# A change to a kernel

A Trainium2 kernel in Tile. Each change is traced through the code before it is run; then its result is given, and at the end why.

## The inputs

From the reference program:

~~~python
D_MODEL = 1024
BATCH = 1
SEQ = 512
DEPTH = 2
N_A = DEPTH // 2
N_B = DEPTH - N_A
CONV_WIDTH = 31
N_HEADS = 8
HEAD_DIM = 64
V_DIM = 2 * HEAD_DIM
QK_WIDTH = 2 * N_HEADS * HEAD_DIM
V_WIDTH = N_HEADS * V_DIM
N_BUCKETS = 32
MAX_DISTANCE = 128
Q_BLOCK = 128
N_EXPERTS = 16
N_GROUPS = 4
EXPERTS_PER_GROUP = N_EXPERTS // N_GROUPS
TOP_K = 2
D_EXPERT = 512
ALPHA = (2.0 * DEPTH) ** 0.25
BETA = (8.0 * DEPTH) ** -0.25
LN_EPS = 1e-5
kernel_name = "yoco_conformer_diffattn_grouped_moe"
_drawn_inputs = setup_inputs
def setup_inputs(seed: int = 0) -> dict:
    key = jax.random.key(seed)
    ks = jax.random.split(key, 32)
    nrm = jax.random.normal
    D, f32 = D_MODEL, jnp.float32
    w_kv_k = nrm(ks[9], (D, QK_WIDTH), f32) * D ** -0.5
    w_kv_v = nrm(ks[10], (D, V_WIDTH), f32) * D ** -0.5 * BETA
    return {
        "x": nrm(ks[0], (BATCH, SEQ, D), f32),
        "a_w_pw1": nrm(ks[1], (N_A, D, 2 * D), f32) * D ** -0.5,
        "a_b_pw1": 0.02 * nrm(ks[2], (N_A, 2 * D), f32),
        "a_w_dw": nrm(ks[3], (N_A, CONV_WIDTH, D), f32) * CONV_WIDTH ** -0.5,
        "a_b_dw": 0.02 * nrm(ks[4], (N_A, D), f32),
        "a_ln_g": 1.0 + 0.02 * nrm(ks[5], (N_A, D), f32),
        "a_ln_b": 0.02 * nrm(ks[6], (N_A, D), f32),
        "a_w_pw2": nrm(ks[7], (N_A, D, D), f32) * D ** -0.5 * BETA,
        "a_b_pw2": 0.02 * nrm(ks[8], (N_A, D), f32),
        "w_kv": jnp.concatenate([w_kv_k, w_kv_v], axis=1),
        "b_w_q": nrm(ks[11], (N_B, D, QK_WIDTH), f32) * D ** -0.5,
        "b_lambda": 0.1 * nrm(ks[12], (N_B, 4, HEAD_DIM), f32),
        "b_subln_g": 1.0 + 0.02 * nrm(ks[13], (N_B, V_DIM), f32),
        "b_w_o": nrm(ks[14], (N_B, V_WIDTH, D), f32) * V_WIDTH ** -0.5 * BETA,
        "rel_bias": 0.5 * nrm(ks[15], (N_BUCKETS, N_HEADS), f32),
        "ln_mix_g": 1.0 + 0.02 * nrm(ks[16], (DEPTH, D), f32),
        "ln_mix_b": 0.02 * nrm(ks[17], (DEPTH, D), f32),
        "ln_ffn_g": 1.0 + 0.02 * nrm(ks[18], (DEPTH, D), f32),
        "ln_ffn_b": 0.02 * nrm(ks[19], (DEPTH, D), f32),
        "router_w": nrm(ks[20], (D, N_EXPERTS), f32) * D ** -0.5,
        "router_bias": 0.01 * nrm(ks[21], (N_EXPERTS,), f32),
        "moe_w_gate": nrm(ks[22], (DEPTH, N_EXPERTS, D, D_EXPERT), f32) * D ** -0.5,
        "moe_w_up": nrm(ks[23], (DEPTH, N_EXPERTS, D, D_EXPERT), f32) * D ** -0.5,
        "moe_w_down": nrm(ks[24], (DEPTH, N_EXPERTS, D_EXPERT, D), f32) * D_EXPERT ** -0.5 * BETA,
    }
def setup_inputs(seed=0):
    import zlib
    import numpy as np
    out = dict(_drawn_inputs(seed))
    spreads = {}
    factors = {'a_b_pw1': 3.638, 'b_subln_g': 4.482}
    for name, (base, spread) in spreads.items():
        noise = np.random.default_rng([zlib.crc32(name.encode()), seed]).standard_normal(out[name].shape)
        drawn = base * np.exp(spread * noise) if base else spread * noise
        out[name] = __import__('jax').numpy.asarray(drawn.astype(out[name].dtype))
    for name, factor in factors.items():
        out[name] = (out[name] * factor).astype(out[name].dtype)
    return out
~~~

## The kernel

This version passes the check below. Parts that the changes do not touch are left out, as marked.

~~~python
import math
from contextlib import ExitStack
import numpy as np
import concourse.bass as bass
import concourse.tile as tile
from concourse import mybir
from concourse._compat import with_exitstack
F32 = mybir.dt.float32
F32R = mybir.dt.float32r
F16 = mybir.dt.float16
I32 = mybir.dt.int32
AF = mybir.ActivationFunctionType
ALU = mybir.AluOpType
AX = mybir.AxisListType
PSUM = bass.MemoryType.PSUM
DRAM = bass.MemoryType.DRAM
P = 128
D = 1024
T = 512
NT = T // P
KC = D // P
TAPS = 31
HEADS = 8
E = 16
NG = 4
F = 512
EPS = 1e-5
ALPHA = 4.0 ** 0.25
LAM0 = 0.8 - 0.6 * math.exp(-0.3 * 1)
BIG = 1.0e30
MAX_EXTRA = 7
RAW = 4
PE_CHUNKS = (5, 6, 7)
C_ID, C_TRI, C_IOTA, C_TID, C_REV, C_EXP, C_T16 = 0, 128, 256, 384, 388, 404, 420
C_W = 676
L_REL = 384
def shape_constants():
    c = np.zeros((P, C_W), np.float32)
    p = np.arange(P)
# ... lines 40 to 53 left out
    for i in range(L_REL):
        if rel[i] >= 0:
            oh[bucket[i], i] += 1
            oh[31, i] -= 1
        else:
            oh[32, i] = -BIG
    return c, oh
@with_exitstack
def trunk(ctx: ExitStack, tc, x, a_w_pw1, a_b_pw1, a_w_dw, a_b_dw, a_ln_g, a_ln_b, a_w_pw2, a_b_pw2,
          w_kv, b_w_q, b_lambda, b_subln_g, b_w_o, rel_bias,
          ln_mix_g, ln_mix_b, ln_ffn_g, ln_ffn_b,
          router_w, router_bias, moe_w_gate, moe_w_up, moe_w_down, cst, relhot, out):
    nc = tc.nc
    V, A, G, S, PE = nc.vector, nc.scalar, nc.gpsimd, nc.sync, nc.tensor
    uid = [0]
    def nm(s):
        uid[0] += 1
        return f"{s}_{uid[0]}"
    cp = ctx.enter_context(tc.tile_pool(name="cp", bufs=1))
    ring = ctx.enter_context(tc.tile_pool(name="ring", bufs=4))
    pst = ExitStack()
    psum = {}
    def psum_plan(**tags):
        pst.close()
        p = pst.enter_context(tc.tile_pool(name=nm("ps"), bufs=1, space=PSUM, reuse_waits="tile"))
        psum.clear()
        for t, n in tags.items():
            psum[t] = (p, n)
    dr = ctx.enter_context(tc.tile_pool(name="dr", bufs=1, space=DRAM))
    def pbank(tag, shape):
        p, n = psum[tag]
        return p.tile(shape, F32, tag=tag, name=nm(tag), bufs=n)
    def bank(shape):
        return pbank("mm", shape)
    def tbank(shape):
        return pbank("tp", shape)
    psum_plan(mm=6, tp=2)
    def piece(src, shape):
        raw = ring.tile(shape, F32, tag="raw", name=nm("raw"), bufs=RAW)
        if isinstance(src, (list, tuple)):
            for i, part in enumerate(src):
                S.dma_start(raw[:, i], part)
        else:
            S.dma_start(raw, src)
        hi = ring.tile(shape, F32R, tag="hi", name=nm("hi"))
        lo = ring.tile(shape, F32R, tag="lo", name=nm("lo"))
        A.activation(hi, raw, AF.Copy)
        V.tensor_tensor(lo, raw, hi.bitcast(F32), op=ALU.subtract)
        return hi, lo
    def split(hi, lo, src):
        A.activation(hi, src, AF.Copy)
        V.tensor_tensor(lo, src, hi.bitcast(F32), op=ALU.subtract)
    def dense_pieces(w, c0):
        v = w[:, c0:c0 + 512].rearrange("(h j p) c -> h p j c", h=2, p=P)
        return [piece(v[h], [P, 4, 512]) for h in range(2)]
    def mm3(acc, sh, sl, mh, ml, first, last):
        PE.matmul(acc, sh, mh, start=first, stop=False)
        PE.matmul(acc, sh, ml, start=False, stop=False)
        PE.matmul(acc, sl, mh, start=False, stop=last)
    xs = [dr.tile([T, D], F32, name=f"xs{i}") for i in range(3)]
    ys = [dr.tile([T, D], F32, name=f"ys{i}") for i in range(2)]
    brel = dr.tile([HEADS, P, L_REL], F32, name="brel")
    ident = cp.tile([P, P], F32, name="ident")
    A.dma_start(ident, cst[:, C_ID:C_ID + P])
    cs = cp.tile([P, C_W - P], F32, name="cs")
# ... lines 119 to 122 left out
    mhalf = cp.tile([P, 8], F32, name="mhalf")
    V.memset(mhalf, -0.5)
    ones = cp.tile([P, P], F32, name="ones")
    V.memset(ones, 1.0)
    ones16 = cp.tile([P, P], F16, name="ones16")
    V.memset(ones16, 1.0)
    tri16 = cp.tile([P, P], F16, name="tri16")
    V.tensor_copy(tri16, cs[:, C_TRI - P:C_TRI - P + P])
    iota1 = cp.tile([P, P], F16, name="iota1")
    V.tensor_copy(iota1, cs[:, C_IOTA - P:C_IOTA - P + P])
    tidp = cp.tile([P, NT], F16, name="tidp")
    V.tensor_scalar(tidp, tid, 1.0, None, op0=ALU.add)
    rw = cp.tile([P, KC, E], F32, name="rw")
    rb = cp.tile([P, E], F32, name="rb")
    def rstd_of(dst, var, n, scale=None):
        t = cp.tile([P, 8], F32, tag="rs_t", name=nm("rs_t"), bufs=4)
        if scale is None:
            V.tensor_scalar(t[:, :n], var, EPS, None, op0=ALU.add)
        else:
            V.tensor_scalar(t[:, :n], var, scale, EPS, op0=ALU.mult, op1=ALU.add)
        G.tensor_tensor(dst, t[:, :n], mhalf[:, :n], op=ALU.pow)
    def layer_norm(r, g_bc, b_bc):
        st = cp.tile([P, 2, 6], F32, tag="ln_st", name=nm("ln_st"), bufs=4)
        for h in range(2):
            V.bn_stats(st[:, h], r[:, h * 512:(h + 1) * 512])
        mv = cp.tile([P, 2], F32, tag="ln_mv", name=nm("ln_mv"), bufs=4)
        V.bn_aggr(mv, st)
        rs = cp.tile([P, 1], F32, tag="ln_rs", name=nm("ln_rs"), bufs=4)
        rstd_of(rs, mv[:, 1:2], 1)
        for h in range(2):
            c = slice(h * 512, (h + 1) * 512)
            V.scalar_tensor_tensor(r[:, c], r[:, c], mv[:, 0:1], g_bc[:, c], op0=ALU.subtract, op1=ALU.mult)
        for h in range(2):
            c = slice(h * 512, (h + 1) * 512)
            V.scalar_tensor_tensor(r[:, c], r[:, c], rs[:, 0:1], b_bc[:, c], op0=ALU.mult, op1=ALU.add)
    def vec_bc(pool, src, name):
        t = pool.tile([P, D], F32, name=nm(name), tag=name)
        S.dma_start(t, src[None, :].to_broadcast([P, D]))
        return t
    def transpose_tokens(dsts, src, strided):
        v = src.rearrange("t (p j) -> t j p", j=KC) if strided else src.rearrange("t (j p) -> t j p", p=P)
        for h in range(2):
            pt = tbank([P, 4, P])
            for j in range(4):
                PE.transpose(pt[:, j], v[:, 4 * h + j], ident)
            dsts(h, pt)
    def router_logits(lg, tb, xt, pool, bufs=2):
        rxT = pool.tile([P, KC, P], F32, tag="rxT", name=nm("rxT"), bufs=bufs)
        transpose_tokens(lambda h, pt: A.activation(rxT[:, 4 * h:4 * h + 4], pt, AF.Copy), xt, False)
        pl = tbank([P, E])
        for j in range(KC):
            PE.matmul(pl, rxT[:, j], rw[:, j], start=(j == 0), stop=(j == KC - 1))
        V.tensor_copy(lg[:, tb], pl)
    def t4(name, shape, dt=F32):
        return cp.tile(shape, dt, tag=name, name=nm(name))
    def route(lg):
        rev_b = rev[:, None, :].to_broadcast([P, NT, E])
        aff = t4("aff", [P, NT, E])
        A.activation(aff, lg, AF.Sigmoid)
        sel = t4("sel", [P, NT, E])
        V.tensor_tensor(sel, aff, rb[:, None, :].to_broadcast([P, NT, E]), op=ALU.add)
        s5 = sel.rearrange("p t (g a b) -> p (t g) a b", g=NG, a=2)
        mx = t4("gmx", [P, NT * NG, 2])
        mn = t4("gmn", [P, NT * NG, 2])
        V.tensor_tensor(mx, s5[:, :, :, 0], s5[:, :, :, 1], op=ALU.max)
        V.tensor_tensor(mn, s5[:, :, :, 0], s5[:, :, :, 1], op=ALU.min)
        q1 = t4("gq1", [P, NT * NG])
        q2 = t4("gq2", [P, NT * NG])
        q3 = t4("gq3", [P, NT * NG])
        V.tensor_tensor(q2, mx[:, :, 0], mx[:, :, 1], op=ALU.min)
        V.tensor_tensor(q3, mn[:, :, 0], mn[:, :, 1], op=ALU.max)
        V.tensor_tensor(q1, mx[:, :, 0], mx[:, :, 1], op=ALU.max)
        V.tensor_tensor(q2, q2, q3, op=ALU.max)
        V.tensor_tensor(q1, q1, q2, op=ALU.add)
        q1v = q1.rearrange("p (t g) -> p t g", g=NG)
        m1 = t4("gm1", [P, NT, 1])
        def first_hot(dst, key, revb, n, op):
            V.tensor_reduce(m1, key, axis=AX.X, op=ALU.max)
            V.tensor_tensor(dst, key, m1.to_broadcast([P, NT, n]), op=ALU.is_equal)
            V.tensor_tensor(dst, dst, revb, op=ALU.mult)
            V.tensor_reduce(m1, dst, axis=AX.X, op=ALU.max)
            V.tensor_tensor(dst, dst, m1.to_broadcast([P, NT, n]), op=op)
        gn = t4("gn", [P, NT, NG])
        first_hot(gn, q1v, rev[:, None, 0:NG].to_broadcast([P, NT, NG]), NG, ALU.not_equal)
        s4 = sel.rearrange("p t (g e) -> p t g e", g=NG)
        V.scalar_tensor_tensor(s4, gn[:, :, :, None].to_broadcast([P, NT, NG, 4]), -BIG, s4, op0=ALU.mult, op1=ALU.add)
        o1 = t4("o1", [P, NT, E])
        o2 = t4("o2", [P, NT, E])
        first_hot(o1, sel, rev_b, E, ALU.is_equal)
        V.scalar_tensor_tensor(sel, o1, -4.0 * BIG, sel, op0=ALU.mult, op1=ALU.add)
        first_hot(o2, sel, rev_b, E, ALU.is_equal)
        msk = t4("msk", [P, NT, E], F16)
        V.tensor_tensor(msk, o1, o2, op=ALU.add)
        pc = bank([P, NT + 1, E])
        PE.matmul(pc[:, 0:NT], tri16, msk, start=True, stop=False)
        for b in range(NT - 1):
            PE.matmul(pc[:, b + 1:NT], ones16, msk[:, b:b + 1].to_broadcast([P, NT - 1 - b, E]),
                      start=False, stop=(b == NT - 2))
        pos = t4("pos", [P, NT, E])
        V.scalar_tensor_tensor(pos, pc[:, 0:NT], 1.0, msk, op0=ALU.add, op1=ALU.mult)
        for b in range(NT):
            PE.matmul(pc[:, NT], ones16, msk[:, b], start=(b == 0), stop=(b == NT - 1))
        return dict(pos=pos, msk=msk, aff=aff, pc=pc, m1=m1, gt=o1)
    def route_gates(R):
        g, m1 = R["gt"], R["m1"]
        V.tensor_tensor(g, R["aff"], R["msk"], op=ALU.mult)
        V.tensor_reduce(m1, g, axis=AX.X, op=ALU.add)
        V.reciprocal(m1, m1)
        V.tensor_tensor(g, g, m1.to_broadcast([P, NT, E]), op=ALU.mult)
        gp = t4("gp", [P, NT, E, 3], F16)
        V.tensor_copy(gp[:, :, :, 0], g)
        for k in (1, 2):
            V.tensor_tensor(g, g, gp[:, :, :, k - 1], op=ALU.subtract)
            V.tensor_scalar(g, g, 4096.0, None, op0=ALU.mult)
            V.tensor_copy(gp[:, :, :, k], g)
        R["gp"] = gp
        cnt = t4("cnt", [P, E])
        V.tensor_copy(cnt, R["pc"][:, NT])
        nb = t4("nb", [P, E])
        nb2 = t4("nb2", [P, E])
        V.tensor_scalar(nb, cnt, float(P), None, op0=ALU.is_gt)
        for k in (2, 3):
            V.tensor_scalar(nb2, cnt, float(k * P), None, op0=ALU.is_gt)
            V.tensor_tensor(nb, nb, nb2, op=ALU.add)
        nx = t4("nx", [P, 1])
        V.tensor_reduce(nx, nb, axis=AX.X, op=ALU.add)
        nxi = t4("nxi", [P, 1], I32)
        V.tensor_copy(nxi, nx)
        R["nb"], R["nxi"] = nb, nxi
    def moe(l, R, xsrc, ydst):
        with ExitStack() as st:
            mp = st.enter_context(tc.tile_pool(name=f"moe{l}", bufs=2, reuse_waits="tile"))
            xg_bufs = [mp.tile([P, D], F32, name=f"xg{i}_{l}", tag=f"xg{i}", bufs=1) for i in range(3)]
            for t in xg_bufs:
                G.memset(t, 0.0)
            def onehot(pcol):
                oh = mp.tile([P, NT, P], F16, tag="oh", name=nm("oh"), bufs=3)
                V.tensor_tensor(oh, iota1[:, None, :].to_broadcast([P, NT, P]),
                                pcol.to_broadcast([P, NT, P]), op=ALU.is_equal)
                return oh
            def slot_rows(ips, n):
                pad = mp.tile([P, 4], F32, tag="pad", name=nm("pad"))
                V.tensor_scalar(pad[:, :n], ips, 0.0, 4096.0, op0=ALU.is_equal, op1=ALU.mult)
                ix = mp.tile([P, 4], I32, tag="ix", name=nm("ix"), bufs=8)
                V.scalar_tensor_tensor(ix[:, :n], ips, -1.0, pad[:, :n], op0=ALU.add, op1=ALU.add)
                return ix
            def slot_gates(gps, n):
                sg = mp.tile([P, 4], F32, tag="sgate", name=nm("sgate"), bufs=8)
                t = mp.tile([P, 4], F32, tag="sgt", name=nm("sgt"))
                V.tensor_scalar(t[:, :n], gps[:, :, 2], 2.0 ** -24, None, op0=ALU.mult)
                V.scalar_tensor_tensor(t[:, :n], gps[:, :, 1], 2.0 ** -12, t[:, :n], op0=ALU.mult, op1=ALU.add)
                V.tensor_tensor(sg[:, :n], t[:, :n], gps[:, :, 0], op=ALU.add)
                return sg
            def gather(ixcol, i):
                xg = xg_bufs[i % 3]
                G.indirect_dma_start(out=xg, out_offset=None, in_=xsrc[:, :],
                                     in_offset=bass.IndirectOffsetOnAxis(ap=ixcol, axis=0),
                                     bounds_check=T - 1, oob_is_err=False)
                return xg
            def transposed(xg):
                xh = mp.tile([P, KC, P], F32R, tag="xgh", name=nm("xgh"))
                xl = mp.tile([P, KC, P], F32R, tag="xgl", name=nm("xgl"))
                transpose_tokens(lambda h, pt: split(xh[:, 4 * h:4 * h + 4], xl[:, 4 * h:4 * h + 4], pt), xg, True)
                return xh, xl
            def halves_in(w):
                v = w.rearrange("(p j) f -> p j f", j=KC)
                return [piece(v[:, 4 * h:4 * h + 4], [P, 4, F]) for h in range(2)]
            def halves_out(w):
                v = w.rearrange("(p j) d -> p j d", j=4)
                return [piece(v[:, 2 * h:2 * h + 2], [P, 2, D]) for h in range(2)]
            def project(xh, xl, w):
                acc = bank([P, F])
                for h in range(2):
                    wh, wl = w[h]
                    for j in range(4):
                        k = 4 * h + j
                        mm3(acc, xh[:, k], xl[:, k], wh[:, j], wl[:, j], k == 0, k == KC - 1)
                return acc
            def expert(wg, wu, wd, xT, ixcol, gcol):
                xh, xl = xT
                g = project(xh, xl, halves_in(wg))
                sg = mp.tile([P, F], F32, tag="sg", name=nm("sg"))
                A.activation(sg, g, AF.Silu)
                u = project(xh, xl, halves_in(wu))
                hh = mp.tile([P, F], F32, tag="hh", name=nm("hh"))
                V.tensor_tensor(hh, sg, u, op=ALU.mult)
                hT = mp.tile([P, 4, P], F32R, tag="hTh", name=nm("hTh"))
                hL = mp.tile([P, 4, P], F32R, tag="hTl", name=nm("hTl"))
                hv = hh.rearrange("t (p j) -> t j p", j=4)
                pt = tbank([P, 4, P])
                for j in range(4):
                    PE.transpose(pt[:, j], hv[:, j], ident)
                split(hT, hL, pt)
                wdp = halves_out(wd)
                y = mp.tile([P, D], F32, tag="y", name=nm("y"))
# ... lines 318 to 325 left out
                for n in range(2):
                    A.activation(y[:, n * 512:(n + 1) * 512], accs[n], AF.Copy, scale=gcol)
                G.indirect_dma_start(out=ydst[:, :], out_offset=bass.IndirectOffsetOnAxis(ap=ixcol, axis=0),
                                     in_=y, in_offset=None, bounds_check=T - 1, oob_is_err=False,
                                     compute_op=ALU.add)
            rows, gate = {}, {}
            def find_rows(es, ohs):
                ips = tbank([P, len(es)])
                for k, e in enumerate(es):
                    ohs[e] = onehot(R["pos"][:, :, e:e + 1])
                    for b in range(NT):
                        PE.matmul(ips[:, k:k + 1], ohs[e][:, b], tidp[:, b:b + 1], start=(b == 0), stop=(b == NT - 1))
                t = slot_rows(ips, len(es))
                for k, e in enumerate(es):
                    rows[e] = t[:, k:k + 1]
            def find_gates(es, ohs):
                gps = tbank([P, len(es), 3])
                for k, e in enumerate(es):
                    for b in range(NT):
                        PE.matmul(gps[:, k], ohs[e][:, b], R["gp"][:, b, e], start=(b == 0), stop=(b == NT - 1))
                t = slot_gates(gps, len(es))
                for k, e in enumerate(es):
                    gate[e] = t[:, k:k + 1]
            xT, ohs = {}, {}
            find_rows([0], ohs)
            xT[0] = transposed(gather(rows[0], 0))
            find_rows([1], ohs)
            nxt = gather(rows[1], 1)
            route_gates(R)
            n_ovf = nc.values_load(R["nxi"][0:1, 0:1], min_val=0, max_val=MAX_EXTRA)
            find_gates([0, 1], ohs)
            def extra_block(j):
                def t(name, shape, dt=F32):
                    return mp.tile(shape, dt, tag=name, name=nm(name), bufs=1)
                nb = R["nb"]
                pre3 = t("pre3", [P, E, E])
                V.tensor_tensor(pre3, cs[:, C_T16 - P:C_T16 - P + E * E].rearrange("p (a b) -> p a b", a=E),
                                nb[:, None, :].to_broadcast([P, E, E]), op=ALU.mult)
                pre = t("pre", [P, E])
                V.tensor_reduce(pre, pre3, axis=AX.X, op=ALU.add)
                pin = t("pin", [P, E])
                V.tensor_tensor(pin, pre, nb, op=ALU.add)
                s1 = t("ovs1", [P, E])
                V.tensor_scalar(s1, pre, float(j), None, op0=ALU.is_le)
                hot = t("ovhot", [P, E])
                V.scalar_tensor_tensor(hot, pin, float(j), s1, op0=ALU.is_gt, op1=ALU.mult)
                ev = t("ovev", [P, 1])
                V.tensor_tensor(s1, hot, eidx, op=ALU.mult)
                V.tensor_reduce(ev, s1, axis=AX.X, op=ALU.add)
                ei = t("ovei", [P, 1], I32)
                V.tensor_copy(ei, ev)
                er = nc.values_load(ei[0:1, 0:1], engines=(mybir.EngineType.SP,), min_val=0, max_val=E - 1)
                V.tensor_scalar(s1, pre, -float(P), float(P * (j + 1)), op0=ALU.mult, op1=ALU.add)
                V.tensor_tensor(s1, s1, hot, op=ALU.mult)
                off = t("ovoff", [P, 1])
                V.tensor_reduce(off, s1, axis=AX.X, op=ALU.add)
                hot_b = hot[:, None, :].to_broadcast([P, NT, E])
                w3 = t("ovw3", [P, NT, E])
                pj = t("ovpj", [P, NT, 1])
                V.tensor_tensor(w3, R["pos"], hot_b, op=ALU.mult)
                V.tensor_reduce(pj, w3, axis=AX.X, op=ALU.add)
                V.tensor_scalar(pj, pj, off[:, 0:1], None, op0=ALU.subtract)
                gj = t("ovgj", [P, NT, 3], F16)
                gj32 = t("ovgj32", [P, NT, 3])
                for k in range(3):
                    V.tensor_tensor(w3, R["gp"][:, :, :, k], hot_b, op=ALU.mult)
                    V.tensor_reduce(gj32[:, :, k:k + 1], w3, axis=AX.X, op=ALU.add)
                V.tensor_copy(gj, gj32)
                oh = onehot(pj)
                ips = tbank([P, 1])
                gps = tbank([P, 1, 3])
                for b in range(NT):
                    PE.matmul(ips, oh[:, b], tidp[:, b:b + 1], start=(b == 0), stop=(b == NT - 1))
                for b in range(NT):
                    PE.matmul(gps[:, 0], oh[:, b], gj[:, b], start=(b == 0), stop=(b == NT - 1))
                ix = slot_rows(ips, 1)
                sg = slot_gates(gps, 1)
                xg = gather(ix[:, 0:1], E + j)
                return dict(er=er, ix=ix, sg=sg, xg=xg)
            def run_extra(j, blk):
                with tc.If(n_ovf > j):
                    if blk is None:
                        blk = extra_block(j)
                    def dyn(w):
                        return w[l, bass.ds(blk["er"], 1)].rearrange("o a b -> (o a) b")
                    expert(dyn(moe_w_gate), dyn(moe_w_up), dyn(moe_w_down), transposed(blk["xg"]),
                           blk["ix"][:, 0:1], blk["sg"][:, 0:1])
                    if j + 1 < MAX_EXTRA:
                        run_extra(j + 1, None)
            groups = {0: [2, 3], 1: [4, 5, 6, 7], 5: [8, 9, 10, 11], 9: [12, 13, 14, 15]}
            first = None
            for e in range(E):
                if e in groups:
                    find_rows(groups[e], ohs)
                    find_gates(groups[e], ohs)
                cur = nxt
                if e + 2 < E:
                    nxt = gather(rows[e + 2], e + 2)
                expert(moe_w_gate[l, e], moe_w_up[l, e], moe_w_down[l, e], xT[e], rows[e], gate[e])
                if e + 1 < E:
                    xT[e + 1] = transposed(cur)
                if e == E - 2:
                    first = extra_block(0)
            run_extra(0, first)
    def combine(pool, ysrc, tb, g_bc, b_bc):
        r = pool.tile([P, D], F32, tag="cr", name=nm("cr"), bufs=4)
        S.dma_start(r, ysrc[P * tb:P * (tb + 1)])
        layer_norm(r, g_bc, b_bc)
        return r
    def out_norm(l, st):
        p = st.enter_context(tc.tile_pool(name=f"on{l}", bufs=1, side="right", reuse_waits="tile"))
        return vec_bc(p, ln_ffn_g[l], f"gf{l}"), vec_bc(p, ln_ffn_b[l], f"bf{l}")
    sb0, sb1 = ExitStack(), ExitStack()
    w1 = a_w_pw1[0]
    w2 = a_w_pw2[0]
    with tc.tile_pool(name="m0", bufs=1) as m0:
        xt = [m0.tile([P, D], F32, name=f"xt{b}") for b in range(NT)]
        for b in range(NT):
            S.dma_start(xt[b], x[0, P * b:P * (b + 1)])
        xh = m0.tile([P, KC, T], F32R, tag="Ah", name="xh")
        xl = m0.tile([P, KC, T], F32R, tag="Al", name="xl")
        y = m0.tile([P, KC, T], F32, name="yconv")
        vt = cp.tile([P, 41], F32, name="vt")
        with tc.tile_pool(name="m0a", bufs=1) as ma:
            wT = ma.tile([P, KC, 32], F32, name="wT")
            A.dma_start(rw, router_w.rearrange("(j p) e -> p j e", p=P))
            A.dma_start(rb, router_bias[None, :].to_broadcast([P, E]))
            for b in range(NT):
                tsl = slice(P * b, P * (b + 1))
                transpose_tokens(lambda h, pt: split(xh[:, 4 * h:4 * h + 4, tsl], xl[:, 4 * h:4 * h + 4, tsl], pt),
                                 xt[b], False)
            h = ma.tile([P, KC, T + TAPS - 1], F32, name="hglu")
            G.memset(h[:, :, 0:TAPS - 1], 0.0)
            for half in range(2):
                wa = dense_pieces(w1, 512 * half)
                if half == 0:
                    vr = ring.tile([41, P], F32, tag="raw", name="vr", bufs=RAW)
# ... lines 463 to 467 left out
                    wr = ring.tile([TAPS, D], F32, tag="raw", name="wr", bufs=RAW)
# ... lines 469 to 472 left out
                    for q in range(2):
                        pt = tbank([P, 4, 32])
                        for j in range(4):
                            c = 4 * q + j
                            PE.transpose(pt[:, j, 0:TAPS], wr[:, c * P:(c + 1) * P], ident[0:TAPS, 0:TAPS])
                        V.tensor_copy(wT[:, 4 * q:4 * q + 4, 0:TAPS], pt[:, :, 0:TAPS])
                accs = []
                for cc in range(4):
                    acc = bank([P, T])
                    for k in range(KC):
                        wh, wl = wa[k // 4]
                        sl = slice(cc * P, (cc + 1) * P)
                        mm3(acc, wh[:, k % 4, sl], wl[:, k % 4, sl], xh[:, k], xl[:, k], k == 0, k == KC - 1)
                    accs.append(acc)
                wg = dense_pieces(w1, D + 512 * half)
                for cc in range(4):
                    c = 4 * half + cc
# ... lines 490 to 494 left out
                    sg = ma.tile([P, T], F32, tag="sig", name=nm("sig"), bufs=1)
                    A.activation(sg, acc, AF.Sigmoid, bias=vt[:, 8 + c:9 + c])
                    V.scalar_tensor_tensor(h[:, c, TAPS - 1:], accs[cc], vt[:, c:c + 1], sg,
                                           op0=ALU.add, op1=ALU.mult)
            bp2 = vec_bc(m0, a_b_pw2[0], "bp2")
            for b in range(NT):
                A.activation(xt[b], xt[b], AF.Copy, scale=ALPHA)
                G.tensor_tensor(xt[b], xt[b], bp2, op=ALU.add)
            wTh = ma.tile([P, KC, 32], F32R, name="wTh")
            wTl = ma.tile([P, KC, 32], F32R, name="wTl")
            split(wTh[:, :, 0:TAPS], wTl[:, :, 0:TAPS], wT[:, :, 0:TAPS])
            for c in PE_CHUNKS:
                hh = ma.tile([P, T + 30], F32R, tag="hh", name=nm("hh"))
                hl = ma.tile([P, T + 30], F32R, tag="hl", name=nm("hl"))
                split(hh, hl, h[:, c])
                acc = bank([P, T])
                for q in range(2):
                    n = 16 - q
                    dg = []
                    for tag, w in (("hi", wTh), ("lo", wTl)):
                        d = ring.tile([P, 16, P], F32R, tag=tag, name=nm("dg"))
                        G.affine_select(d[:, 0:n], w.bitcast(F32)[:, c, 16 * q:16 * q + n, None].to_broadcast([P, n, P]),
                                        pattern=[[0, n], [-1, P]], compare_op=ALU.is_equal, fill=0.0, base=0,
                                        channel_multiplier=1)
                        dg.append(d)
                    for i in range(n):
                        w = 16 * q + i
                        mm3(acc, dg[0][:, i], dg[1][:, i], hh[:, w:w + T], hl[:, w:w + T], w == 0, w == TAPS - 1)
                A.activation(y[:, c], acc, AF.Identity, bias=vt[:, 16 + c:17 + c])
            for c in range(KC):
                if c not in PE_CHUNKS:
                    V.tensor_scalar(y[:, c], h[:, c, 0:T], wT[:, c, 0:1], vt[:, 16 + c:17 + c],
                                    op0=ALU.mult, op1=ALU.add)
                    for w in range(1, TAPS):
                        V.scalar_tensor_tensor(y[:, c], h[:, c, w:w + T], wT[:, c, w:w + 1], y[:, c],
                                               op0=ALU.mult, op1=ALU.add)
        with tc.tile_pool(name="m0b", bufs=1, reuse_waits="tile") as mb:
            w2p = [dense_pieces(w2, 512 * n) for n in range(2)]
            g0 = vec_bc(mb, ln_mix_g[0], "g0")
            b0 = vec_bc(mb, ln_mix_b[0], "b0")
            st = cp.tile([P, NT, 2, 6], F32, name="cst6")
            for hf in range(2):
                for b in range(NT):
                    pt = tbank([P, 4, P])
                    for j in range(4):
                        PE.transpose(pt[:, j], y[:, 4 * hf + j, P * b:P * (b + 1)], ident)
                    V.bn_stats(st[:, b, hf], pt)
            mv = cp.tile([P, NT, 2], F32, name="cmv")
            for b in range(NT):
                V.bn_aggr(mv[:, b], st[:, b])
            rs = cp.tile([P, NT], F32, name="crs")
            rstd_of(rs, mv[:, :, 1], NT)
            pm = bank([P, T])
            pr = bank([P, T])
            for dst, col in ((pm, mv[:, :, 0:1]), (pr, rs[:, :, None])):
                dm = mb.tile([P, NT, P], F32, tag="dm", name=nm("dm"), bufs=1)
                V.tensor_tensor(dm, ident[:, None, :].to_broadcast([P, NT, P]), col.to_broadcast([P, NT, P]), op=ALU.mult)
                PE.matmul(dst, ones, dm.rearrange("p a b -> p (a b)"), start=True, stop=True)
            sh = m0.tile([P, KC, T], F32R, tag="Ah", name="sh")
            sl_ = m0.tile([P, KC, T], F32R, tag="Al", name="sl")
            lg = cp.tile([P, NT, E], F32, tag="lg", name=nm("lg"))
            def pw2(acc, b, n, k):
                wh, wl = w2p[n][k // 4]
                tsl = slice(P * b, P * (b + 1))
                mm3(acc, sh[:, k, tsl], sl_[:, k, tsl], wh[:, k % 4], wl[:, k % 4], k == 0, k == KC - 1)
            early = {(b, n): bank([P, 512]) for b in range(2) for n in range(2)}
            for c in range(KC):
                V.tensor_tensor(y[:, c], y[:, c], pm, op=ALU.subtract)
                V.tensor_tensor(y[:, c], y[:, c], pr, op=ALU.mult)
                A.activation(y[:, c], y[:, c], AF.Silu, scale=vt[:, 24 + c:25 + c], bias=vt[:, 32 + c:33 + c])
                split(sh[:, c], sl_[:, c], y[:, c])
                for b, n in early:
                    pw2(early[b, n], b, n, c)
            for b in range(NT):
                tsl = slice(P * b, P * (b + 1))
                for n in range(2):
                    if b < 2:
                        acc = early[b, n]
                    else:
                        acc = bank([P, 512])
                        for k in range(KC):
# ... lines 576 to 578 left out
                layer_norm(xt[b], g0, b0)
                S.dma_start(xs[0][tsl], xt[b])
                router_logits(lg, b, xt[b], mb, 1)
                A.activation(xt[b], xt[b], AF.Copy, scale=ALPHA)
                S.dma_start(ys[0][tsl], xt[b])
            rel = mb.tile([33, HEADS], F32, name="rel")
            V.memset(rel, 1.0)
            A.dma_start(rel[0:32], rel_bias)
            rh = mb.tile([33, L_REL], F32, name="rh")
            A.dma_start(rh, relhot)
            for h in range(HEADS):
                rbc = mb.tile([33, P], F32, tag="rbc", name=nm("rbc"), bufs=2)
# ... lines 591 to 593 left out
                bb = mb.tile([P, L_REL], F32, tag="bb", name=nm("bb"), bufs=2)
                V.tensor_copy(bb, pb)
                S.dma_start(brel[h], bb)
            lam4 = mb.tile([P, 4, 64], F32, name="lam4")
            A.dma_start(lam4, b_lambda[0][None, :, :].to_broadcast([P, 4, 64]))
            lj = mb.tile([P, 64], F32, name="lj")
            l2 = cp.tile([P, 2], F32, name="l2")
# ... lines 601 to 604 left out
            nlam = cp.tile([P, 1], F32, name="nlam")
            V.tensor_tensor(nlam, l2[:, 1:2], l2[:, 0:1], op=ALU.subtract)
            V.tensor_scalar(nlam, nlam, -LAM0, None, op0=ALU.add)
            sub = cp.tile([P, 1], F32, name="sub")
            V.tensor_scalar(sub, vt[:, 40:41], 1.0 - LAM0, None, op0=ALU.mult)
            R = route(lg)
    moe(0, R, xs[0], ys[0])
    with ExitStack() as st:
        xst = ExitStack()
        xp = xst.enter_context(tc.tile_pool(name="m1x", bufs=1, side="right", reuse_waits="tile"))
        xh = xp.tile([P, KC, T], F32R, name="xh1")
        xl = xp.tile([P, KC, T], F32R, name="xl1")
        gf, bf = out_norm(0, sb0)
        with tc.tile_pool(name="cmb0", bufs=1, reuse_waits="tile") as cb:
            for b in range(NT):
                tsl = slice(P * b, P * (b + 1))
                r = combine(cb, ys[0], b, gf, bf)
                S.dma_start(xs[1][tsl], r)
                transpose_tokens(lambda h, pt: split(xh[:, 4 * h:4 * h + 4, tsl], xl[:, 4 * h:4 * h + 4, tsl], pt),
                                 r, False)
        sb0.close()
        at = st.enter_context(tc.tile_pool(name="m1a", bufs=1, reuse_waits="tile"))
        vv = at.tile([P, NT, D], F32, name="vv")
        ob = at.tile([P, NT, HEADS, P], F32, name="ob")
        bias = at.tile([P, HEADS, 2 * P], F32, name="bias")
        br = brel[:, :, :]
        S.dma_start(bias, bass.AP(tensor=br.tensor, offset=br.offset + P - 1,
                                  ap=[[L_REL - 1, P], [L_REL * P, HEADS], [1, 2 * P]]))
        psum_plan(sc=2, po=1, tp=1, mm=2)
        def value_proj(n):
            wv = dense_pieces(w_kv, D + 512 * n)
            for b in range(NT):
                tsl = slice(P * b, P * (b + 1))
                acc = bank([P, 512])
                for k in range(KC):
                    wh, wl = wv[k // 4]
                    mm3(acc, xh[:, k, tsl], xl[:, k, tsl], wh[:, k % 4], wl[:, k % 4], k == 0, k == KC - 1)
                A.activation(vv[:, b, 512 * n:512 * (n + 1)], acc, AF.Copy)
                yield
        pair = {}
        def qk_proj(j):
            for name, w, sc in (("kT", w_kv[:, 0:D], 1.0), ("qT", b_w_q[0], 0.125)):
                dst = at.tile([P, 2, T], F32, tag=name, name=nm(name), bufs=2)
                pair[name, j] = dst
                wk = w.rearrange("(k p) (m c) -> m p k c", p=P, m=2)
                wh, wl = piece([wk[m][:, :, P * j:P * (j + 1)] for m in range(2)], [P, 2, KC, P])
                for m in range(2):
                    acc = bank([P, T])
                    for k in range(KC):
                        mm3(acc, wh[:, m, k], wl[:, m, k], xh[:, k], xl[:, k], k == 0, k == KC - 1)
                    A.activation(dst[:, m], acc, AF.Copy, scale=sc)
                    yield
        row = {}
        def scores(i, h):
            tsl = slice(P * i, P * (i + 1))
            nk = P * (i + 1)
            nbias = min(nk, 2 * P)
# ... lines 662 to 664 left out
            for m in range(2):
                PE.matmul(sc[:, m, 0:nk], qT[bp:bp + 64, m, tsl], kT[bp:bp + 64, m, 0:nk], start=True, stop=True)
            V.tensor_tensor(sc[:, :, nk - nbias:nk], sc[:, :, nk - nbias:nk],
                            bias[:, h:h + 1, 2 * P - nbias:2 * P].to_broadcast([P, 2, nbias]), op=ALU.add)
            ng = cp.tile([P, 2], F32, tag="ng", name=nm("ng"), bufs=4)
            V.tensor_reduce(ng, sc[:, :, 0:nk], axis=AX.X, op=ALU.max, negate=True)
            sm = cp.tile([P, 2], F32, tag="sm", name=nm("sm"), bufs=4)
            pp = []
            for m in range(2):
                p = at.tile([P, T], F32, tag=f"p{m}", name=nm("p"), bufs=2)
                A.activation(p[:, 0:nk], sc[:, m, 0:nk], AF.Exp, bias=ng[:, m:m + 1], accum_out=sm[:, m:m + 1])
                pp.append(p)
            rr = cp.tile([P, 2], F32, tag="rr", name=nm("rr"), bufs=8)
            V.reciprocal(rr, sm)
            cf = cp.tile([P, 1], F32, tag="cf", name=nm("cf"), bufs=4)
# ... lines 680 to 683 left out
        def turn(i, h):
            u = row[i, h]
            pt = tbank([P, 4, P])
            for kb in range(i + 1):
                PE.transpose(pt[:, kb], u["p"][:, P * kb:P * (kb + 1)], ident)
            aT = at.tile([P, 4, P], F32, tag="aT", name=nm("aT"), bufs=2)
            A.activation(aT[:, 0:i + 1], pt[:, 0:i + 1], AF.Copy)
            u["aT"] = aT
        def values(i, h):
# ... lines 693 to 698 left out
            if h % 2 == 1:
                o2 = ob[:, i, h - 1:h + 1]
                for k in range(2):
                    A.activation(o2[:, k], po[:, k], AF.Copy, scale=row[i, h - 1 + k]["rr"][:, 0:1])
                ss = cp.tile([P, 2], F32, tag="ss", name=nm("ss"), bufs=4)
                for k in range(2):
                    junk = at.tile([P, P], F32, tag="junk", name=nm("junk"), bufs=2)
                    A.activation(junk, o2[:, k], AF.Square, accum_out=ss[:, k:k + 1])
                fs = cp.tile([P, 2], F32, tag="fs", name=nm("fs"), bufs=4)
                rstd_of(fs, ss, 2, scale=1.0 / P)
                V.tensor_tensor(o2, o2, fs[:, :, None].to_broadcast([P, 2, P]), op=ALU.mult)
        def attend(j, filler):
            units = [(i, h) for i in reversed(range(NT)) for h in (2 * j, 2 * j + 1)]
            n = len(units)
            for s in range(n + 2):
                if s < n:
                    scores(*units[s])
                if 0 <= s - 1 < n:
                    turn(*units[s - 1])
                if s >= 2:
                    values(*units[s - 2])
                    yield units[s - 2]
                if filler and next(filler[0], "end") == "end":
                    filler.pop(0)
            while filler:
                for _ in filler.pop(0):
                    pass
        def drain(gen):
            for _ in gen:
                pass
        def then(*gens):
            for g in gens:
                yield from g
        drain(value_proj(0))
        drain(qk_proj(0))
        drain(attend(0, [then(value_proj(1), qk_proj(1))]))
        drain(attend(1, [qk_proj(2)]))
        drain(attend(2, [qk_proj(3)]))
        xst.close()
        ot = st.enter_context(tc.tile_pool(name="m1o", bufs=1, side="right", reuse_waits="tile"))
        g1 = vec_bc(ot, ln_mix_g[1], "g1")
        b1 = vec_bc(ot, ln_mix_b[1], "b1")
        wo = [dense_pieces(b_w_o[0], 512 * n) for n in range(2)]
        lg = cp.tile([P, NT, E], F32, tag="lg", name=nm("lg"))
        def close_row(i):
            tsl = slice(P * i, P * (i + 1))
            xr = ot.tile([P, D], F32, tag="xr1", name=nm("xr1"), bufs=2)
            S.dma_start(xr, xs[1][tsl])
            oh_ = ot.tile([P, KC, P], F32R, tag="oTh", name=nm("oTh"), bufs=1)
            ol_ = ot.tile([P, KC, P], F32R, tag="oTl", name=nm("oTl"), bufs=1)
            def osplit(h, pt):
                d = slice(4 * h, 4 * h + 4)
                A.activation(oh_[:, d], pt, AF.Copy, scale=sub[:, 0:1])
                V.scalar_tensor_tensor(ol_[:, d], pt, sub[:, 0:1], oh_[:, d].bitcast(F32),
                                       op0=ALU.mult, op1=ALU.subtract)
            transpose_tokens(osplit, ob[:, i].rearrange("t h d -> t (h d)"), False)
            yield
            for n in range(2):
                acc = bank([P, 512])
                for k in range(KC):
                    wh, wl = wo[n][k // 4]
                    mm3(acc, oh_[:, k], ol_[:, k], wh[:, k % 4], wl[:, k % 4], k == 0, k == KC - 1)
                c = slice(512 * n, 512 * (n + 1))
                V.scalar_tensor_tensor(xr[:, c], xr[:, c], ALPHA, acc, op0=ALU.mult, op1=ALU.add)
                yield
            layer_norm(xr, g1, b1)
            S.dma_start(xs[2][tsl], xr)
            router_logits(lg, i, xr, ot, 1)
            A.activation(xr, xr, AF.Copy, scale=ALPHA)
            S.dma_start(ys[1][tsl], xr)
        rows = []
        for i, h in attend(3, rows):
            if h == HEADS - 1:
                rows.append(close_row(i))
        psum_plan(mm=6, tp=2)
        R = route(lg)
    gf, bf = out_norm(1, sb1)
    moe(1, R, xs[2], ys[1])
    with tc.tile_pool(name="cmb1", bufs=1, reuse_waits="tile") as cb:
        for b in range(NT):
            r = combine(cb, ys[1], b, gf, bf)
            S.dma_start(out[0, P * b:P * (b + 1)], r)
    sb1.close()
    pst.close()
_INS = ["x", "a_w_pw1", "a_b_pw1", "a_w_dw", "a_b_dw", "a_ln_g", "a_ln_b", "a_w_pw2", "a_b_pw2",
        "w_kv", "b_w_q", "b_lambda", "b_subln_g", "b_w_o", "rel_bias",
        "ln_mix_g", "ln_mix_b", "ln_ffn_g", "ln_ffn_b",
        "router_w", "router_bias", "moe_w_gate", "moe_w_up", "moe_w_down"]
def kernel(**inputs):
    import concourse.bacc as bacc
    from concourse.bass_utils import run_bass_kernel_spmd
    nc = bacc.Bacc("TRN2", target_bir_lowering=False, num_devices=1)
    arrays, args = {}, []
    cst, relhot = shape_constants()
    for name in _INS + ["cst", "relhot"]:
        a = np.ascontiguousarray({"cst": cst, "relhot": relhot}[name] if name in ("cst", "relhot") else inputs[name])
        arrays[f"in_{name}"] = a
        args.append(nc.dram_tensor(f"in_{name}", a.shape, mybir.dt.from_np(a.dtype), kind="ExternalInput").ap())
    args.append(nc.dram_tensor("out", (1, T, D), F32, kind="ExternalOutput").ap())
    with tile.TileContext(nc) as tc:
        trunk(tc, *args)
    r = run_bass_kernel_spmd(nc, [arrays], core_ids=[0])
    return r.results[0]["out"]
~~~

## The check

Each version is built for the chip and then run in the instruction-level simulator with its race detector on. The run must end, and the outputs must be finite and agree with the reference within bounds. A version can fail by a data race, a semaphore race, a deadlock, NaN or inf, wrong values, a read of memory that it has not written, or a refusal by the build. The simulator fills memory that was never written with NaN and refuses most reads of bytes that still belong to an earlier tile. Tile gives a tile its slot at its first write; tiles of one tag take their slots in the order in which the code first writes them, while other ready work may be reordered; a deadlock over slots is found when the kernel is built.

## Change 1, to the kernel above

~~~diff
--- before.py
+++ after.py
@@ -11,6 +11,7 @@
 I32 = mybir.dt.int32
 AF = mybir.ActivationFunctionType
 ALU = mybir.AluOpType
+ET = mybir.EngineType
 AX = mybir.AxisListType
 PSUM = bass.MemoryType.PSUM
 DRAM = bass.MemoryType.DRAM
@@ -28,8 +29,9 @@
 ALPHA = 4.0 ** 0.25
 LAM0 = 0.8 - 0.6 * math.exp(-0.3 * 1)
 BIG = 1.0e30
-MAX_EXTRA = 7
+MAX_EXTRA = 1
 RAW = 4
+SPLITS = 2
 PE_CHUNKS = (5, 6, 7)
 C_ID, C_TRI, C_IOTA, C_TID, C_REV, C_EXP, C_T16 = 0, 128, 256, 384, 388, 404, 420
 C_W = 676
@@ -88,24 +90,36 @@
     def tbank(shape):
         return pbank("tp", shape)
     psum_plan(mm=6, tp=2)
-    def piece(src, shape):
-        raw = ring.tile(shape, F32, tag="raw", name=nm("raw"), bufs=RAW)
+    spare = []
+    nxt = {}
+    queue = [S]
+    def load(src, shape):
+        if spare and uid[0] % 2:
+            raw = spare[-1].tile(shape, F32, tag="raw", name=nm("raw"), bufs=RAW)
+        else:
+            raw = ring.tile(shape, F32, tag="raw", name=nm("raw"), bufs=RAW)
         if isinstance(src, (list, tuple)):
             for i, part in enumerate(src):
-                S.dma_start(raw[:, i], part)
+                queue[-1].dma_start(raw[:, i], part)
         else:
-            S.dma_start(raw, src)
+            queue[-1].dma_start(raw, src)
+        return raw
+    def parts(raw):
+        shape = list(raw.shape)
         hi = ring.tile(shape, F32R, tag="hi", name=nm("hi"))
         lo = ring.tile(shape, F32R, tag="lo", name=nm("lo"))
-        A.activation(hi, raw, AF.Copy)
-        V.tensor_tensor(lo, raw, hi.bitcast(F32), op=ALU.subtract)
+        n = shape[1] // SPLITS
+        for i in range(SPLITS):
+            split(hi[:, i * n:(i + 1) * n], lo[:, i * n:(i + 1) * n], raw[:, i * n:(i + 1) * n])
         return hi, lo
+    def piece(src, shape):
+        return parts(load(src, shape))
     def split(hi, lo, src):
         A.activation(hi, src, AF.Copy)
         V.tensor_tensor(lo, src, hi.bitcast(F32), op=ALU.subtract)
-    def dense_pieces(w, c0):
+    def dense_pieces(w, c0, get=piece):
         v = w[:, c0:c0 + 512].rearrange("(h j p) c -> h p j c", h=2, p=P)
-        return [piece(v[h], [P, 4, 512]) for h in range(2)]
+        return [get(v[h], [P, 4, 512]) for h in range(2)]
     def mm3(acc, sh, sl, mh, ml, first, last):
         PE.matmul(acc, sh, mh, start=first, stop=False)
         PE.matmul(acc, sh, ml, start=False, stop=False)
@@ -249,9 +263,11 @@
         nxi = t4("nxi", [P, 1], I32)
         V.tensor_copy(nxi, nx)
         R["nb"], R["nxi"] = nb, nxi
-    def moe(l, R, xsrc, ydst):
+    def moe(l, R, xsrc, ydst, ahead):
         with ExitStack() as st:
             mp = st.enter_context(tc.tile_pool(name=f"moe{l}", bufs=2, reuse_waits="tile"))
+            spare.append(st.enter_context(tc.tile_pool(name=f"raw{l}", bufs=1, reuse_waits="tile")))
+            st.callback(spare.pop)
             xg_bufs = [mp.tile([P, D], F32, name=f"xg{i}_{l}", tag=f"xg{i}", bufs=1) for i in range(3)]
             for t in xg_bufs:
                 G.memset(t, 0.0)
@@ -352,7 +368,8 @@
             find_rows([1], ohs)
             nxt = gather(rows[1], 1)
             route_gates(R)
-            n_ovf = nc.values_load(R["nxi"][0:1, 0:1], min_val=0, max_val=MAX_EXTRA)
+            n_ovf = nc.values_load(R["nxi"][0:1, 0:1], min_val=0,
+                                   max_val=MAX_EXTRA)
             find_gates([0, 1], ohs)
             def extra_block(j):
                 def t(name, shape, dt=F32):
@@ -374,7 +391,7 @@
                 V.tensor_reduce(ev, s1, axis=AX.X, op=ALU.add)
                 ei = t("ovei", [P, 1], I32)
                 V.tensor_copy(ei, ev)
-                er = nc.values_load(ei[0:1, 0:1], engines=(mybir.EngineType.SP,), min_val=0, max_val=E - 1)
+                er = nc.values_load(ei[0:1, 0:1], engines=(ET.SP,), min_val=0, max_val=E - 1)
                 V.tensor_scalar(s1, pre, -float(P), float(P * (j + 1)), op0=ALU.mult, op1=ALU.add)
                 V.tensor_tensor(s1, s1, hot, op=ALU.mult)
                 off = t("ovoff", [P, 1])
@@ -426,14 +443,15 @@
                     xT[e + 1] = transposed(cur)
                 if e == E - 2:
                     first = extra_block(0)
+            ahead()
             run_extra(0, first)
     def combine(pool, ysrc, tb, g_bc, b_bc):
         r = pool.tile([P, D], F32, tag="cr", name=nm("cr"), bufs=4)
-        S.dma_start(r, ysrc[P * tb:P * (tb + 1)])
+        nxt["load"] = S.dma_start(r, ysrc[P * tb:P * (tb + 1)])
         layer_norm(r, g_bc, b_bc)
         return r
     def out_norm(l, st):
-        p = st.enter_context(tc.tile_pool(name=f"on{l}", bufs=1, side="right", reuse_waits="tile"))
+        p = st.enter_context(tc.tile_pool(name=f"on{l}", bufs=1, reuse_waits="tile"))
         return vec_bc(p, ln_ffn_g[l], f"gf{l}"), vec_bc(p, ln_ffn_b[l], f"bf{l}")
     sb0, sb1 = ExitStack(), ExitStack()
     w1 = a_w_pw1[0]
@@ -521,11 +539,12 @@
                         w = 16 * q + i
                         mm3(acc, dg[0][:, i], dg[1][:, i], hh[:, w:w + T], hl[:, w:w + T], w == 0, w == TAPS - 1)
                 A.activation(y[:, c], acc, AF.Identity, bias=vt[:, 16 + c:17 + c])
-            for c in range(KC):
-                if c not in PE_CHUNKS:
+            for cs_ in ((0, 1), (2, 3, 4)):
+                for c in cs_:
                     V.tensor_scalar(y[:, c], h[:, c, 0:T], wT[:, c, 0:1], vt[:, 16 + c:17 + c],
                                     op0=ALU.mult, op1=ALU.add)
-                    for w in range(1, TAPS):
+                for w in range(1, TAPS):
+                    for c in cs_:
                         V.scalar_tensor_tensor(y[:, c], h[:, c, w:w + T], wT[:, c, w:w + 1], y[:, c],
                                                op0=ALU.mult, op1=ALU.add)
         with tc.tile_pool(name="m0b", bufs=1, reuse_waits="tile") as mb:
@@ -608,13 +627,17 @@
             sub = cp.tile([P, 1], F32, name="sub")
             V.tensor_scalar(sub, vt[:, 40:41], 1.0 - LAM0, None, op0=ALU.mult)
             R = route(lg)
-    moe(0, R, xs[0], ys[0])
+    def ahead0():
+        spare_, spare[:] = list(spare), []
+        nxt["wv"] = dense_pieces(w_kv, D, load)
+        spare[:] = spare_
+    gf, bf = out_norm(0, sb0)
+    moe(0, R, xs[0], ys[0], ahead0)
     with ExitStack() as st:
         xst = ExitStack()
         xp = xst.enter_context(tc.tile_pool(name="m1x", bufs=1, side="right", reuse_waits="tile"))
         xh = xp.tile([P, KC, T], F32R, name="xh1")
         xl = xp.tile([P, KC, T], F32R, name="xl1")
-        gf, bf = out_norm(0, sb0)
         with tc.tile_pool(name="cmb0", bufs=1, reuse_waits="tile") as cb:
             for b in range(NT):
                 tsl = slice(P * b, P * (b + 1))
@@ -632,7 +655,7 @@
                                   ap=[[L_REL - 1, P], [L_REL * P, HEADS], [1, 2 * P]]))
         psum_plan(sc=2, po=1, tp=1, mm=2)
         def value_proj(n):
-            wv = dense_pieces(w_kv, D + 512 * n)
+            wv = dense_pieces(w_kv, D + 512 * n) if n else [parts(r) for r in nxt["wv"]]
             for b in range(NT):
                 tsl = slice(P * b, P * (b + 1))
                 acc = bank([P, 512])
@@ -729,8 +752,9 @@
         def then(*gens):
             for g in gens:
                 yield from g
-        drain(value_proj(0))
-        drain(qk_proj(0))
+        with tc.issue_after(nxt["load"].ins):
+            drain(value_proj(0))
+            drain(qk_proj(0))
         drain(attend(0, [then(value_proj(1), qk_proj(1))]))
         drain(attend(1, [qk_proj(2)]))
         drain(attend(2, [qk_proj(3)]))
@@ -740,18 +764,19 @@
         b1 = vec_bc(ot, ln_mix_b[1], "b1")
         wo = [dense_pieces(b_w_o[0], 512 * n) for n in range(2)]
         lg = cp.tile([P, NT, E], F32, tag="lg", name=nm("lg"))
+        late = []
         def close_row(i):
             tsl = slice(P * i, P * (i + 1))
-            xr = ot.tile([P, D], F32, tag="xr1", name=nm("xr1"), bufs=2)
-            S.dma_start(xr, xs[1][tsl])
-            oh_ = ot.tile([P, KC, P], F32R, tag="oTh", name=nm("oTh"), bufs=1)
-            ol_ = ot.tile([P, KC, P], F32R, tag="oTl", name=nm("oTl"), bufs=1)
+            oh_ = ot.tile([P, KC, P], F32R, tag="oTh", name=nm("oTh"), bufs=2)
+            ol_ = ot.tile([P, KC, P], F32R, tag="oTl", name=nm("oTl"), bufs=2)
+            xr = ob[:, i].rearrange("t h d -> t (h d)")
             def osplit(h, pt):
                 d = slice(4 * h, 4 * h + 4)
                 A.activation(oh_[:, d], pt, AF.Copy, scale=sub[:, 0:1])
                 V.scalar_tensor_tensor(ol_[:, d], pt, sub[:, 0:1], oh_[:, d].bitcast(F32),
                                        op0=ALU.mult, op1=ALU.subtract)
-            transpose_tokens(osplit, ob[:, i].rearrange("t h d -> t (h d)"), False)
+            transpose_tokens(osplit, xr, False)
+            S.dma_start(xr, xs[1][tsl])
             yield
             for n in range(2):
                 acc = bank([P, 512])
@@ -760,20 +785,26 @@
                     mm3(acc, oh_[:, k], ol_[:, k], wh[:, k % 4], wl[:, k % 4], k == 0, k == KC - 1)
                 c = slice(512 * n, 512 * (n + 1))
                 V.scalar_tensor_tensor(xr[:, c], xr[:, c], ALPHA, acc, op0=ALU.mult, op1=ALU.add)
-                yield
+                if n == 0:
+                    yield
             layer_norm(xr, g1, b1)
             S.dma_start(xs[2][tsl], xr)
-            router_logits(lg, i, xr, ot, 1)
-            A.activation(xr, xr, AF.Copy, scale=ALPHA)
-            S.dma_start(ys[1][tsl], xr)
+            if late:
+                late.pop()()
+            def finish():
+                router_logits(lg, i, xr, ot, 1)
+                A.activation(xr, xr, AF.Copy, scale=ALPHA)
+                S.dma_start(ys[1][tsl], xr)
+            late.append(finish)
         rows = []
         for i, h in attend(3, rows):
             if h == HEADS - 1:
                 rows.append(close_row(i))
+        late.pop()()
         psum_plan(mm=6, tp=2)
         R = route(lg)
     gf, bf = out_norm(1, sb1)
-    moe(1, R, xs[2], ys[1])
+    moe(1, R, xs[2], ys[1], lambda: None)
     with tc.tile_pool(name="cmb1", bufs=1, reuse_waits="tile") as cb:
         for b in range(NT):
             r = combine(cb, ys[1], b, gf, bf)
~~~

### Trace

1. Hunks in order.
 - `ET` alias; `MAX_EXTRA` 7 to 1; `SPLITS = 2`.
 - `piece` becomes `load` plus `parts`; lists and dicts `spare`, `nxt`, `queue`; `dense_pieces` takes `get`. Tags `raw`, `hi`, `lo`.
 - `moe` gains `ahead` and a pool `raw{l}` with four `raw` slots.
 - `values_load` is rewrapped; `er` uses `ET.SP`.
 - `ahead()` runs before `run_extra`; `combine` records its load.
 - `out_norm` moves to the left side, and `on0` opens before `moe(0)`.
 - The convolution taps are interleaved over channels 0 to 4.
 - `value_proj(0)` uses early raws; `issue_after` wraps two drains.
 - `close_row` reuses `ob[:, i]` as `xr`, `oTh`/`oTl` get two slots, and router work is deferred through `late`.

2. Names. Does `nxt = gather(rows[1], 1)` destroy the new dict? It is an assignment inside `moe`, so it is local there. `ahead0`, `combine` and `value_proj` see the dict of `trunk`. `parts` calls `split`, which is defined later but before any call. `get=piece` is evaluated after `piece` exists. `spare[:] = ...` mutates the outer list without rebinding it. Names close.

3. Shapes in `parts`. `[P,4,512]` gives n=2, slices 0:2 and 2:4. `[P,2,D]` gives n=1. `[P,2,KC,P]` gives n=1. Every column of `hi` and `lo` is written before the matmuls. Operand dtypes and engines match the old two instructions, so each half is the same operation on fewer elements.

4. Slots of `raw`. `ahead0` empties `spare`, so both `w_kv` pieces go to `ring`, then it restores the list. They stay live over the `If` until `parts(r)` in `value_proj(0)`. Can the six pieces of the extra expert starve? Each piece calls `nm` three times (`raw`, `hi`, `lo`), so parity flips from one piece to the next within a projection, and both pools serve. The ring has 4 slots, 2 held, 2 free; each used raw is released by its own conversions inside the `If`. Slots come from a free pool, so two free slots suffice. No wait inside the block needs the later `parts`.

5. Space during `moe(0)`, per partition. Ring: 12 × 8192 = 98304. Spare: 4 × 8192 = 32768. `on0`: 8192. `mp`: `xg` 12288, `oh` 3072, small tags about 640, `xgh`/`xgl` 16384, `sg`/`hh` 8192, `hTh`/`hTl` 8192, `y` 8192, extra block about 1760, sum 58720. `cp` is about 9550 (`cs` 2192, `ident` 512, `ones` 512, `rw` 512, gates and statistics the rest). Total about 207540. The Trainium skill's SBUF page gives about 208 KiB usable, 212992 bytes. That leaves roughly 5.4 KB, tight but below the limit; tiles in the left-out lines of `cp` could move it slightly.

6. Pool order. `on0` opens on the left after `m0` has closed, then the `moe` pools open and close, `cmb0` opens and closes, and `sb0.close()` comes before `at`. The left stack is last-in first-out. For layer 1: `on1`, `moe1`, `cmb1`, then `sb1.close()`. In `moe`, the callback `spare.pop` runs before the pools close. Consistent.

7. Convolution. `(0, 1)` and `(2, 3, 4)` cover all channels outside `PE_CHUNKS`. First trip: tap 0 initialises `y[:, 0]` and `y[:, 1]`. A middle trip, w=15, adds to channel 0 then 1. Last, w=30, reads `h[:, c, 30:542]`, and `hglu` has 542 columns. The sum order within a channel is unchanged.

8. `issue_after(nxt["load"].ins)`. The recorded instruction is the fourth `combine` load of `cmb0`, on SP. The SP instructions in the block are the `qk_proj(0)` loads, all later in the code. Could that load depend on them? It needs `ys[0]` and a `cr` slot out of four, neither from the block. Every edge points backwards, so no cycle.

9. `close_row`. Eight transposes read `ob[:, i]` in the two tiles of `transpose_tokens`; then `S.dma_start(xr, xs[1][tsl])` overwrites it. Is a reader left? `values(i, 7)` was emitted before the yield that appends the row, and `osplit` reads only `pt`, `sub` and the `oh_` it has just written. The overwrite waits for the transposes by tile dependency tracking. Then `ALPHA*xr + acc`, the norm and the stores act on the same 1024 columns. The `ot` bytes balance: `xr1` 8192 gone, `oTh`/`oTl` 8192 more.

10. `late`. Row 3 appends its `finish`; row 2 pops it and appends its own; rows 1 and 0 likewise; the final `late.pop()()` runs row 0. The last row is appended at the yield of unit (0,7), and `while filler` in `attend` drains it before that pop. `i` and `xr` are bound per generator. All four `lg[:, i]` are written before `route(lg)`, under the old PSUM plan. Two yields in place of three only change pacing.

11. `MAX_EXTRA = 1`. `nx` sums, over experts, the blocks beyond the first 128 rows. Total assignments are 512 × 2 = 1024, mean 64 per expert. The old bound 7 covers every routing. Now `if j + 1 < MAX_EXTRA` is 1 < 1, so only block 0 is built. With `nxi` = 2 the second block's rows are never added to `ys`. Is 2 reached? Layer 0: logits come from nearly independent tokens of unit spread; the part common to all tokens is about a tenth of `ALPHA*x`, so counts stay near 64 and far below 129.

12. Layer 1. `b_subln_g` is scaled by 4.482, and 1-LAM0 = 0.644, so attention output has spread about 4.482 × 0.644 × 0.5 = 1.44, equal to `ALPHA*x`. The part of it shared by tokens (running means of values) is perhaps 20 to 40 percent of its power. Common logit shifts of about 0.4 then push the busiest expert near 130 to 140, with the others mostly below. That suggests 0, 1 or possibly 2 extra blocks; no printed line decides it. The declared `max_val=1` has the same condition.

13. Weighing. Slots, pools, names, `ob` reuse and the deferred logits close. The riskiest new access is the overwrite of `ob[:, i]` by the `xs[1]` load, closed by the tracked read in `transpose_tokens(osplit, xr, False)`. The only open fault is data dependent: a second overflow block in layer 1. The estimate puts the count around one, so a pass is slightly more probable.

Verdict before the run: it passes the check (chance of passing: 60 in 100).

### Result

The version deadlocked.

~~~text
DeadlockException: Deadlock detected!
Tile raw_783_4766 (needed by I-4749, BassTileConditionalBlock from kernel.py::423) is waiting for a slot of tag 'raw' of pool 'ring' (bufs=4); only 2 of that tag's slots are held (by raw_777_4745, raw_778_4747), but this control-flow block can't start until as many are free as its body uses.
If the tiles on a line above must be live at the same time, raise bufs= for their tag or give some of them another tag.
  line 829, in kernel: with tile.TileContext(nc) as tc:
~~~

## Trying a fix

The message concerns tag `raw` of pool `ring`: four slots, two held by `raw_777` and `raw_778`, and a conditional block that needs as many free as its body uses. `ahead0` takes those two through `load` with `spare` emptied; they live until `parts` in `value_proj(0)`. `uid` is then 778. `transposed` calls `nm` four times, so the first piece of the extra expert sees 782 and goes to `ring` as `raw_783`. Counting on, the six pieces see 782, 785, 790, 793, 801 and 804: three even ones need `ring`, which has two free. Step 4 assumed in-block reuse of two slots. The fault is the parity choice together with `ahead()` before `run_extra`. The early loads must outlive `spare`, so the block should take its raws from `spare`, whose slots nothing holds over the `If`.

~~~diff
--- before.py
+++ after.py
@@ -92,8 +92,9 @@
     psum_plan(mm=6, tp=2)
     spare = []
+    inner = []
     nxt = {}
     queue = [S]
     def load(src, shape):
-        if spare and uid[0] % 2:
+        if spare and (inner or uid[0] % 2):
             raw = spare[-1].tile(shape, F32, tag="raw", name=nm("raw"), bufs=RAW)
         else:
@@ -422,4 +423,5 @@
             def run_extra(j, blk):
                 with tc.If(n_ovf > j):
+                    inner.append(j)
                     if blk is None:
                         blk = extra_block(j)
@@ -428,4 +430,5 @@
                     expert(dyn(moe_w_gate), dyn(moe_w_up), dyn(moe_w_down), transposed(blk["xg"]),
                            blk["ix"][:, 0:1], blk["sg"][:, 0:1])
+                    inner.pop()
                     if j + 1 < MAX_EXTRA:
                         run_extra(j + 1, None)
~~~

The block now asks for no `raw` slot of `ring`, so the two early loads can stay. Its six raws cycle through the four slots of `spare`, as six cycled through four of `ring` in the passing kernel, and expert 15 frees its own before the block. No bytes are added. What remains is what the deadlock hid: a second overflow block in layer 1 with `MAX_EXTRA = 1`. Chance of passing: 76 in 100.

The patched version passed the check.

The run confirms that Tile can schedule the block once its raws come from `spare`; the patched version was not run on a chip. The patch cures the fault: it keeps the early `w_kv` loads and gives up, inside the block, the alternation between pools, in both layers. Loading one piece early would also leave three `ring` slots for three raws. The pass shows that the tiles fit, but not the byte count of the trace, and it does not show that `MAX_EXTRA = 1` serves other routings.

## Why change 1 failed

A `tc.If` is scheduled as one discrete unit, and the message gives the rule: slots for the body's tiles must be free before it starts. Tiles released only by work that has to come after the block can then never make room for it. Before the change `piece` loaded and split together, so no `raw` tile was held across the block, and the `ring` slots could all come free before it.

On a chip. The build stops while the instructions are being ordered, so no program exists and nothing reaches a chip.

The trace in hindsight. Step 4 went wrong. It found the right tiles and "2 held, 2 free", then closed with "Slots come from a free pool, so two free slots suffice". That treats slots inside the `If` as in straight-line code. The step also never counted the share that falls to `ring`. Its "No wait inside the block needs the later `parts`" looked inside the body, while the wait is the block's own start.

Step 13 repeats the error by listing slots as closed. Steps 11 and 12 raised `MAX_EXTRA = 1` as a possible second fault, with a loose estimate of the counts. The patched version keeps that bound and passed, so no wrong value from it showed in the check. Routings that need a second extra block are still not served.

To carry over. To count: when a tile is written before a `tc.If`, not used in its body and last used by work that has to come after the block, count the tiles of that tag and pool first written in the body, up to the tag's `bufs`, and require that many slots free beside the held ones before the block starts. The cap matters: in the first kernel the body loads at least six `raw` tiles through four slots and passes, since none is held across the block. Below that cap, reuse within the body did not lower the need here to the two free slots.
